# A change to a kernel

A Trainium2 kernel in raw Bass. Each change is traced through the code before it is run; then its result is given, and at the end why.

## The inputs

From the reference program:

~~~python
D_MODEL = 1024
BATCH = 1
SEQ = 256
DEPTH = 1
D_MIX = D_MODEL
D_CONV = D_MIX // 2
D_RET = D_MIX - D_CONV
N_RET_HEADS = 4
RET_HEAD_DIM = D_RET // N_RET_HEADS
CONV_WIDTH = 31
CHUNK = 128
D_FF = ((8 * D_MODEL // 3 + 255) // 256) * 256
D_PLE = 256
ROPE_BASE = 10000.0
EPS = 1e-6
D_IN = 2 * D_CONV + 4 * D_RET
GRID_W = 64
MEM_LEN = 256
HG_HEADS = 8
HG_DIM = 128
HG_WIDTH = HG_HEADS * HG_DIM
HG_CHUNK = 64
NA_HEADS = 8
NA_DIM = 64
NA_WIDTH = NA_HEADS * NA_DIM
NA_KH = 8
NA_KW = 16
CA_HEADS = 4
CA_DIM = 128
CA_WIDTH = CA_HEADS * CA_DIM
N_BRANCH = 3
D_FF_2 = 2816
CONV_W = 3
F_FLOOR = 1e-12
MASK_NEG = -1e30
IN_SIZES = (HG_WIDTH,) * 5 + (NA_WIDTH,) * 3 + (CA_WIDTH,) + (D_MODEL,) * N_BRANCH
IN_COLS = sum(IN_SIZES)
_drawn_inputs = setup_inputs
def setup_inputs(seed=0):
    out = dict(first_inputs(seed))
    for name, value in second_inputs(seed + 1).items():
        if name != "x":
            out[name + "_2"] = value
    return out
def setup_inputs(seed=0):
    import zlib
    import numpy as np
    out = dict(_drawn_inputs(seed))
    spreads = {}
    factors = {'mix_pre_norm': 4.206,
     'conv_dw_b': 4.367,
     'conv_ln_w': 7.924,
     'conv_ln_b': 8.0,
     'mix_post_norm': 7.139,
     'ffn_pre_norm': 7.204,
     'ffn_post_norm': 8.0,
     'ple_post_norm': 27.666,
     'norm_mix_2': 8.0,
     'hg_gnorm_2': 8.0,
     'na_rpb_2': 33.574,
     'mem_norm_2': 21.428,
     'norm_ffn_2': 19.438,
     'conv_b_2': 39.753,
     'norm_final_2': 21.562}
    for name, (base, spread) in spreads.items():
        noise = np.random.default_rng([zlib.crc32(name.encode()), seed]).standard_normal(out[name].shape)
        drawn = base * np.exp(spread * noise) if base else spread * noise
        out[name] = __import__('jax').numpy.asarray(drawn.astype(out[name].dtype))
    for name, factor in factors.items():
        out[name] = (out[name] * factor).astype(out[name].dtype)
    return out
~~~

## The kernel

This version passes the check below. Parts that the changes do not touch are left out, as marked.

~~~python
from contextlib import ExitStack
import numpy as np
import concourse.bass as bass
from concourse import mybir
P = 128
D = 1024
S = 256
KT = D // P
DC = 512
DFF = 2816
FT = DFF // P
CW = 31
SHARED = 16
EPS = 1e-6
# ... lines 15 to 19 left out
UNITS = 4
UB = 8
# ... lines 22 to 62 left out
        before = [m for m in RING if m < n and b in filled_banks(m) + read_banks(m)]
# ... lines 64 to 93 left out
STAT = {name: n for n, (name, _) in enumerate(STATS)}
ROOTS = [name for name, _ in STATS if name != "ln_mean"]
SQ_BEFORE = {name: sum(c for _, c in STATS[:n]) for n, (name, _) in enumerate(STATS)}
# ... lines 97 to 102 left out
GAINS = ("mix_pre", "mem", "mix_post", "ffn_pre", "ffn_post", "ple_post", "mix2", "ffn2", "final")
TOKEN_NORMS = [("mix_pre", 0), ("mix_pre", 1), ("mem", 0), ("mem", 1),
               ("mix_post", 0), ("ffn_pre", 0), ("mix_post", 1), ("ffn_pre", 1), ("ffn_post", 0), ("ffn_post", 1),
               ("ple_post", 0), ("ple_post", 1), ("mix2", 0), ("mix2", 1),
               ("ffn2", 0), ("ffn2", 1), ("final", 0), ("final", 1)]
NORM = {key: n for n, key in enumerate(TOKEN_NORMS)}
# ... lines 109 to 114 stand in the diff
def lo_count(u, who):
    return sum(1 for e in LO_ENGINE[:u + 1] if e == who)
def ahead_target(n):
    return min(NUNITS, FIRST_BLOCK[n] // UB + UNITS)
def split_target(n):
    return min(NUNITS, (FIRST_BLOCK[n + 1] - 1) // UB + UNITS)
def behind_target(n):
    return min(NUNITS, FIRST_BLOCK[n + 1] // UB + UNITS)
def freed_count(n, who):
    return sum(1 for f in FILLS[:n + 1] if f[3] == who)
def program(nc, x_tok, mem_tok, pt, wstream, wproj, vecs, gains, consts, rope_tab, decay_tab, rpb, out, toep):
    ctx = ExitStack()
    with ctx:
        def sb(name, shape):
            return ctx.enter_context(nc.sbuf_tensor(name, [P] + shape, F32))
        def sem(name):
            return ctx.enter_context(nc.semaphore(name))
# ... lines 132 to 134 left out
        def place(name, shape, dt=F32, offset=None):
            size = int(np.prod(shape)) * 4
            if offset is None:
                offset = top[0]
                top[0] += (size + 31) // 32 * 32
            assert offset + size <= base + 4 * SBUF_WORDS, (name, offset + size - base)
            return nc.alloc_sbuf_tensor_at(name, [P] + shape, dt, offset=offset)
        w_hi = place("w_hi", [UNITS, UB, P], R32)
        w_lo = place("w_lo", [UNITS, UB, P], R32)
        h_both = place("h", [KT, 2, S], R32)
        h = h_both[:].rearrange("p k b s -> p b k s")
        arena = (top[0] + 127) // 128 * 128
        top[0] = arena + 1024 * ARENA_KIB
        raw = place("raw", [RAW, 16, P])
        x = place("x", [2, D])
        y = place("y", [KT, S])
        sq = place("sq", [KT, S])
# ... lines 152 to 157 stand in the diff
        spare = place("spare", [16])
        gate_tmp = place("gate_tmp", [2, 2, S])
        prod_tmp = place("prod_tmp", [2, S])
        mem_k = place("mem_k", [CA, S])
        mem_v = place("mem_v", [2, DC])
        lb = place("lb", [6, 16])
        soft = place("soft", [2, 3, 2])
# ... lines 165 to 170 stand in the diff
        k_raw = at(13, "k_raw", RET, S)
        v_ret = at(17, "v_ret", 2, DC)
        g_ret = at(21, "g_ret", RET, S)
        o_ret = at(25, "o_ret", RET, S)
        s_ret = at(29, "s_ret", RET, 384)
# ... lines 176 to 181 left out
        diag = at(67, "diag", CW, P)
        mem = at(25, "mem", 2, D)
        mix = at(35, "mix", 2, KT, S, dt=R32)
        ff = at(0, "ff", 2, FT, S, dt=R32)
        w_ple = at(9, "w_ple", 2, D)
# ... lines 187 to 193 stand in the diff
        k_fb = at(16, "k_fb", 2, HG, S)
        q_bf = at(32, "q_bf", 2, HG, S)
        k_f, k_b, q_b, q_f = k_fb[:, 0], k_fb[:, 1], q_bf[:, 0], q_bf[:, 1]
        v_hg = at(48, "v_hg", 2, D)
        st_hg = at(56, "st_hg", HG, 4 * P)
# ... lines 199 to 216 left out
        y_tok = y[:].rearrange("p a s -> p (a s)").rearrange("p (t d) -> p t d", t=2)
        q_tok = sq[:].rearrange("p a s -> p (a s)").rearrange("p (t d) -> p t d", t=2)
# ... lines 219 to 222 left out
        acc = ctx.enter_context(nc.psum_tensor("acc", [P, 2, D], F32))
        acc4 = acc[:].rearrange("p t (b a s) -> p (t b) a s", b=2, a=2)
        sc = [acc[:, i // 2, 512 * (i % 2):512 * (i % 2) + 512] for i in range(4)]
        mix_keys = sem("mix_keys")
        load_x = [sem(f"load_x{i}") for i in range(2)]
# ... lines 228 to 230 left out
        load_gain = {name: sem("load_gain_" + name) for name in GAINS}
# ... lines 232 to 248 left out
        mean_ready = sem("mean_ready")
        dev_ready = sem("dev_ready")
        e_ready = sem("e_ready")
        t_full = sem("t_full")
# ... lines 253 to 261 left out
        gate_done = sem("gate_done")
        sq_ready = sem("sq_ready")
        stat_done = sem("stat_done")
        root_done = sem("root_done")
# ... lines 266 to 271 stand in the diff
        diag_conv = sem("diag_conv")
        diag_out = sem("diag_out")
        rope_ready = sem("rope_ready")
        sc_done = sem("sc_done")
# ... lines 276 to 310 left out
        out_ready = sem("out_ready")
# ... lines 312 to 326 left out
        def wait_summed(eng, name, j):
            eng.wait_ge(summed, WIDE_FILLS.index((name, j)) + 1)
        def flat(b):
            return b[:].rearrange("p a s -> p (a s)")
        def first_unit(name):
            return FIRST_BLOCK[fi(name)] // UB
        def end_unit(name):
            return FIRST_BLOCK[fi(name) + 1] // UB
        def wait_sum(eng, name, tt):
            if tt == 0:
                eng.wait_ge(acc_done, SUMS.index(name) + 1)
# ... lines 338 to 344 stand in the diff
        def gate_slot(name, j):
            return (freed_count(fi(name, j), "dve") - 1) % 2
        def wait_gate_slot(eng, name, j):
            d = freed_count(fi(name, j), "dve") - 1
# ... lines 349 to 366 left out
        def unit_of_raw(u):
            return raw[:, (u // 2) % RAW, UB * (u % 2):UB * (u % 2) + UB]
        def as_f32(v):
            return v.bitcast(F32)
        def partners(first, b):
            n = first.shape[-1] * (first.shape[1] if len(first.shape) == 3 else 1)
            return bass.AP(tensor=first.tensor, offset=first.offset,
                           ap=[first.ap[0], [2 * b, n // (2 * b)], [HG * S + b, 2], [1, b]])
        block = ctx.enter_context(nc.Block())
        @block.sync
        def _(sp):
# ... lines 378 to 387 stand in the diff
                        c = lo_count(2 * (n - RAW) + 1, who)
                        if c:
                            sp.wait_ge(lo_ready[who], c)
                if n == FIRST_BLOCK[fi("mhg", 1)] // 16:
                    sp.wait_ge(toep_row, 16)
                    sp.wait_ge(level_ready, 1 + len(LEVELS))
                    for half in range(2):
                        for hd in range(NA):
                            off = (hd * 15 + 5 - half) * P
                            src = bass.AP(tensor=toep.tensor, offset=toep.offset + off, ap=[[1, 64], [P, 6], [1, 64]])
                            sp.dma_start(toep_t[64 * half:64 * half + 64, hd].rearrange("p (d c) -> p d c", c=64),
                                         src).then_inc(toep_load, 16)
                sp.dma_start(raw[:, n % RAW], wstream[n]).then_inc(slot_ready[n % RAW], 16)
                if n == 0:
                    sp.dma_start(vec[:], vecs).then_inc(load_params, 16)
                    sp.dma_start(con[:, P:3 * P], consts[:, P:3 * P]).then_inc(load_params, 16)
                if n == 1:
                    sp.dma_start(mem[:], mem_tok).then_inc(load_mem, 16)
                    load_row("mem")
                if n == 6:
                    sp.dma_start(rope[:], rope_tab).then_inc(load_side, 16)
                    sp.dma_start(decay[:], decay_tab).then_inc(load_side, 16)
                    sp.dma_start(con[:, 3 * P:], consts[:, 3 * P:]).then_inc(load_side, 16)
                if n == FIRST_BLOCK[fi("wout")] // 16 + 2:
                    sp.wait_ge(sc_done, SC_RO + RET)
                    sp.dma_start(p_in[:], pt).then_inc(load_ple, 16)
                    sp.dma_start(w_ple[:], wproj).then_inc(load_ple, 16)
                if n == FIRST_BLOCK[fi("wout")] // 16 + 3:
                    sp.wait_ge(diag_conv, 5)
                    load_row("mix_post")
                    load_row("ffn_pre")
                if n == FIRST_BLOCK[fi("ff", 4)] // 16:
                    sp.wait_ge(pe_step, fill_step(fi("ff", 0)))
# ... lines 421 to 423 left out
                if n == FIRST_BLOCK[fi("wout2")] // 16:
                    sp.wait_ge(pe_step, fill_step(fi("mca", 3)))
                    load_row("ffn2")
                if n == FIRST_BLOCK[fi("up", 4)] // 16:
                    sp.wait_ge(pe_step, fill_step(fi("up", 0)))
                    load_row("final")
            for p in range(4):
                tt, half = divmod(p, 2)
                sp.wait_ge(out_ready, p + 1)
                sp.dma_start(out[:, tt, 512 * half:512 * half + 512], y_tok[:, tt, 512 * half:512 * half + 512]
                             ).then_inc(stored, 16)
            sp.wait_ge(stored, 64)
        @block.gpsimd
        def _(pool):
            chain = [0]
            def link(ins):
                chain[0] += 1
                ins.then_inc(pool_chain, 1)
                return chain[0]
# ... lines 443 to 450 left out
            def feed(target):
                for u in range(fed[0], target):
                    if LO_ENGINE[u] == "pool":
                        pool.wait_ge(hi_ready, u + 1)
                        nc.gpsimd.tensor_tensor(w_lo[:, u % UNITS], unit_of_raw(u), as_f32(w_hi[:, u % UNITS]),
                                                ALU.subtract).then_inc(lo_ready["pool"], 1)
                fed[0] = max(fed[0], target)
            feed(ahead_target(fi("mhg", 1)))
            pool.wait_ge(toep_load, 16 * 2 * NA)
            for half in range(2):
# ... lines 461 to 470 left out
                pool.wait_ge(toep_sel, half + 1)
            feed(NUNITS)
        @block.scalar
        def _(act):
            A = nc.scalar.activation
            chain = [0]
            fed = [0]
            def feed(target):
                for u in range(fed[0], target):
                    if u % 2 == 0:
                        act.wait_ge(slot_ready[(u // 2) % RAW], 16 * (u // 2 // RAW + 1))
                    if u >= UNITS:
                        act.wait_ge(pe_step, unit_step(u - UNITS))
                    nc.scalar.copy(w_hi[:, u % UNITS], unit_of_raw(u)).then_inc(hi_ready, 1)
                fed[0] = max(fed[0], target)
            def mean_square(name, tt, src, spare_out):
                n = NORM[name, tt]
                A(spare_out, src, ACT.Square, scale=1.0 / 32.0, accum_out=sums[:, 0, n:n + 1]).then_inc(mean_ready, 1)
            def deviation(name, tt):
                n = NORM[name, tt]
                act.wait_ge(mean_ready, n + 1)
                A(sums[:, 1, n:n + 1], sums[:, 0, n:n + 1], ACT.Sqrt, bias=eps[:, 0:1]).then_inc(dev_ready, 1)
            def sum_squares(stage, name, tt):
                wait_sum(act, stage, tt)
                mean_square(name, tt, acc[:, tt], q_tok[:, tt])
                deviation(name, tt)
            def x_squares(stage, name, tt):
# ... lines 498 to 503 stand in the diff
            def feed_next(stage, count):
                feed(end_unit(stage) + count)
            def root(name, n=S):
                act.wait_ge(stat_done, STAT[name] + 1)
                if STAT[name]:
                    act.wait_ge(stat_read, STAT[name])
                A(std[:, 0:n], st[:, 0:n], ACT.Sqrt, bias=eps[:, 0:1]).then_inc(root_done, 1)
            def prime(func):
                prime.count += 1
                A(spare[:, prime.count:prime.count + 1], spare[:, 0:1], func)
            prime.count = 0
            def level_keys(i):
                b = LEVELS[i]
                act.wait_ge(level_ready, i + 1)
                for half in range(2):
                    dst = k_mix[half].rearrange("p a s -> p (a s)").rearrange("p (n two b) -> p n two b", two=2, b=b)
                    nc.scalar.copy(dst, partners(k_f[:, 4 * half:4 * half + 4], b)).then_inc(mix_keys, 1)
# ... lines 521 to 529 left out
            def copy_fill(name, j, dst, func=None, view=None):
                wait_fill(name, j)
                src = bank(name, j)[:]
                if func is None:
                    nc.scalar.copy(dst, src).then_inc(freed["act"], 1)
                else:
                    A(dst, src, func).then_inc(freed["act"], 1)
            act.wait_ge(eps_ready, 2)
            prime(ACT.Sqrt)
            for tt in range(2):
                act.wait_ge(load_x[tt], 16)
# ... lines 541 to 553 left out
            def build_diag(group, t):
                for w in range(8 * group, min(8 * group + 8, CW)):
                    A(diag[:, w], mat("ident"), ACT.Identity, scale=col("dw_w", 4 * w + t)).then_inc(diag_ready, 1)
            for j in range(4):
                wait_fill("conv", j)
                wait_gate_slot(act, "conv", j)
                A(gate_tmp[:, gate_slot("conv", j), 0], bank("conv", j)[:, 1], ACT.Sigmoid).then_inc(gate_done, 1)
                build_diag(j, 2)
            act.wait_ge(lb_exp, 1)
            A(lb[:, 1], lb[:, 0], ACT.Exp).then_inc(lb_exp, 1)
# ... lines 564 to 567 left out
            for g in range(4):
                act.wait_ge(diag_conv, g + 1)
                if g == 3:
                    A(conv_y[:, 2], sc[3][:, 0:S], ACT.Identity, bias=col("dw_b", 2)).then_inc(diag_out, 1)
# ... lines 572 to 580 left out
            for hd in range(RET):
                act.wait_ge(sc_done, SC_RO + hd + 1)
                A(sq[:, 4 + hd], sc[hd][:, 0:S], ACT.Square).then_inc(ret_squares, 1)
                nc.scalar.copy(o_ret[:, hd], sc[hd][:, 0:S]).then_inc(o_copied, 1)
            for hd in range(RET):
                act.wait_ge(ret_stat, hd + 1)
                A(ret_inv[:, hd], sc[hd][:, 0:S], ACT.Sqrt, bias=eps[:, 0:1]).then_inc(ret_root, 1)
            act.wait_ge(conv_ready, 2)
            A(sq[:, 0:4], conv_y[:], ACT.Square).then_inc(sq_ready, 1)
# ... lines 590 to 596 left out
            for j in range(4):
                A(conv_y[:, j], conv_y[:, j], ACT.Silu, bias=col("ln_b", j), scale=col("ln_w", j)).then_inc(mix_full, 1)
# ... lines 599 to 624 left out
            for j in range(23):
                if j < 22:
# ... lines 627 to 629 left out
                    A(gate_tmp[:, gate_slot("ff", j), 0], bank("ff", j)[:, 0], ACT.Silu).then_inc(gate_done, 1)
# ... lines 631 to 646 left out
            def ple_gate(tt):
                wait_sum(act, "ple", tt)
                A(y_tok[:, tt], acc[:, tt], ACT.Sigmoid).then_inc(gate_done, 1)
# ... lines 650 to 676 left out
            for stage, f, k in (("hff", f_f, k_f), ("hfb", f_b, k_b)):
                for j in range(4):
                    wait_fill(stage, j)
                    A(f[:, 2 * j:2 * j + 2], bank(stage, j)[:], ACT.Sigmoid)
                    A(k[:, 2 * j:2 * j + 2], bank(stage, j)[:], ACT.Sigmoid, scale=-1.0).then_inc(freed["act"], 1)
# ... lines 682 to 686 left out
            def cross():
                prime(ACT.Sqrt)
                for g in range(4):
                    act.wait_ge(sc_done, SC_CROSS + g + 1)
                    nc.scalar.copy(st_hg[:, 2 * g:2 * g + 2, P:3 * P],
                                   sc[g][:].rearrange("p (a b) -> p a b", a=2)).then_inc(st_cross, 1)
            def hg_outputs():
                for g in range(5):
                    if g < 4:
                        act.wait_ge(sc_done, SC_HGO + g + 1)
                        o = sc[g][:].rearrange("p (a b) -> p a b", a=2)
                        A(hg_sq[:, 2 * g:2 * g + 2], o, ACT.Square).then_inc(hg_squares, 1)
                        nc.scalar.copy(o_hg[:, 2 * g:2 * g + 2], o).then_inc(o_copied, 1)
                    if g:
                        act.wait_ge(hg_stat, g)
                        A(hg_sq[:, 2 * g - 2:2 * g], sc[g - 1][:].rearrange("p (a b) -> p a b", a=2), ACT.Sqrt,
                          bias=eps[:, 0:1]).then_inc(hg_root, 1)
# ... lines 704 to 722 left out
            def att_exp(a):
                act.wait_ge(logits_ready, a + 1)
                for t in range(2):
                    if HEADS[a][0] == "na":
                        src, scale = probs[:, a % 2, t * S:t * S + S], 1.0
                    else:
                        src, scale = sc[a % 2][:, t * S:t * S + S], float(P) ** -0.5
                    ins = A(probs[:, a % 2, t * S:t * S + S], src, ACT.Exp, bias=soft[:, a % 2, 0, t:t + 1],
                            scale=scale, accum_out=soft[:, a % 2, 1, t:t + 1])
                ins.then_inc(exp_ready, 1)
            def att_turn(a):
# ... lines 734 to 736 left out
                nc.scalar.copy(probs_t[:, a % 2], sc[2][:]).then_inc(pt_ready, 1)
            def att_out(a):
# ... lines 739 to 742 left out
                if kind == "ca":
                    nc.scalar.copy(o_ca[:, 0, i], sc[3][:, 0:S]).then_inc(o_att, 1)
                else:
                    nc.scalar.copy(o_na[:, 0, i // 2], sc[3][:, 0:S]).then_inc(o_att, 1)
# ... lines 747 to 757 left out
            for i, (name, j) in enumerate(MERGE_FILLS):
                wait_fill(name, j)
                wait_gate_slot(act, name, j)
                A(gate_tmp[:, gate_slot(name, j), 0], bank(name, j)[:, 0], ACT.Tanh, scale=0.5).then_inc(gate_done, 1)
                if i >= 17:
                    merge_split(i - 17)
                att_slot(i + 1)
# ... lines 765 to 775 stand in the diff
            for j in range(24):
                if j < 22:
                    wait_fill("up", j)
                    wait_summed(act, "up", j)
                    if j >= 2:
                        act.wait_ge(up_full, j - 1)
                    for i in range(2):
                        ins = A(gate_tmp[:, j % 2, i], bank("up", j)[:, i], ACT.Identity,
                                bias=col("conv_b", 22 * i + j), scale=col("conv_w", 44 + 22 * i + j))
                    ins.then_inc(up_lin, 1)
                if 1 <= j <= 22:
                    i = j - 1
                    wait_read(act, "up", i)
                    A(gate_tmp[:, i % 2, 0], gate_tmp[:, i % 2, 0], ACT.Gelu_apprx_tanh).then_inc(gelu_done, 1)
                if j >= 2:
                    act.wait_ge(up_full, j - 1)
                    nc.scalar.copy(ff[:, 0, j - 2], prod_tmp[:, j % 2]).then_inc(f_hi, 1)
# ... lines 793 to 799 stand in the diff
            chain = [0]
            def link(ins):
                chain[0] += 1
                ins.then_inc(dve_chain, 1)
                return chain[0]
            def after(n):
                dve.wait_ge(dve_chain, n)
            def over(v, n):
                return v.unsqueeze(1).to_broadcast([P, n, S])
            def root(name, dst, n=S):
                dve.wait_ge(root_done, ROOTS.index(name) + 1)
# ... lines 811 to 813 left out
            def feed(target):
                for u in range(fed[0], target):
                    if LO_ENGINE[u] == "dve":
                        dve.wait_ge(hi_ready, u + 1)
                        V.tensor_tensor(w_lo[:, u % UNITS], unit_of_raw(u), as_f32(w_hi[:, u % UNITS]),
                                        ALU.subtract).then_inc(lo_ready["dve"], 1)
                fed[0] = max(fed[0], target)
# ... lines 821 to 826 left out
            def feed_next(stage, count):
                feed(end_unit(stage) + count)
            def wait_gain(name):
                dve.wait_ge(load_gain[name], 16)
            def inverse(name, tt):
                n = NORM[name, tt]
                dve.wait_ge(dev_ready, n + 1)
                after(link(V.reciprocal(sums[:, 2, n:n + 1], sums[:, 1, n:n + 1])))
                return sums[:, 2, n:n + 1]
            def sum_scaled(name, tt):
                dve.wait_ge(mean_ready, NORM[name, tt] + 1)
                return link(V.tensor_tensor(y_tok[:, tt], acc[:, tt], gain[name][:], ALU.mult))
            def post_add(name, tt, scaled):
                r = inverse(name, tt)
                after(scaled)
                V.scalar_tensor_tensor(out=x[:, tt], in0=y_tok[:, tt], scalar=r, in1=x[:, tt], op0=ALU.mult,
                                       op1=ALU.add).then_inc(x_ready, 1)
            def x_normed(stage, name, tt, signal):
                dve.wait_ge(x_ready, 2 * SUMS.index(stage) + tt + 1)
                normed(x, name, tt, signal)
            def normed(src, name, tt, signal):
# ... lines 848 to 855 stand in the diff
                                ALU.subtract).then_inc(freed["dve"], 1)
            def wait_gate(count):
                dve.wait_ge(gate_done, count)
# ... lines 859 to 870 stand in the diff
            V.tensor_tensor(lb[:, 0], logits, logits, ALU.subtract).then_inc(lb_exp, 1)
            seen, tap_of = [0] * 4, [0, 0, CW, SHARED]
            def tap(j):
                w = tap_of[j]
                tap_of[j] = w + 1
                src = conv_in[:, j, w:w + S]
                weight = col("dw_w", w * 4 + j)
                if w == (SHARED if j == 3 else 0):
                    seen[j] = link(V.tensor_scalar(conv_y[:, j], src, weight, col("dw_b", j), ALU.mult, ALU.add))
                    return
                after(seen[j])
                ins = V.scalar_tensor_tensor(out=conv_y[:, j], in0=src, scalar=weight, in1=conv_y[:, j],
                                             op0=ALU.mult, op1=ALU.add)
# ... lines 884 to 894 left out
            for j in range(4):
# ... lines 896 to 898 left out
                V.tensor_tensor(conv_in[:, j, CW - 1:], bank("conv", j)[:, 0], gate_tmp[:, gate_slot("conv", j), 0],
                                ALU.mult).then_inc(freed["dve"], 1)
                if j == 1:
                    wait_gain("mem")
# ... lines 903 to 908 left out
            def rope_of(i, t):
# ... lines 910 to 917 left out
                V.tensor_tensor(t[:], rope_a[:], rope_b[:], ALU.add).then_inc(rope_ready, 1)
# ... lines 919 to 929 left out
            V.tensor_scalar(lb[:, 5], lb[:, 4], -1.0, 1.0, ALU.mult, ALU.add).then_inc(lb_ready, 1)
# ... lines 931 to 937 left out
            for hd in range(RET):
                dve.wait_ge(sc_done, SC_RET + hd + 1)
                V.tensor_tensor(s_ret[:, hd], sc[hd][:, 0:384], decay[:, hd], ALU.mult).then_inc(s_ready, 1)
# ... lines 941 to 946 left out
            def ret_gate(g):
                after(ret_norm.done)
                o = o_ret[:, 2 * g:2 * g + 2]
                V.tensor_tensor(o, o, g_ret[:, 2 * g:2 * g + 2], ALU.mult).then_inc(ret_full, 1)
# ... lines 951 to 957 left out
            V.tensor_tensor(conv_y[:, 3], conv_y[:, 3], st[:, S:2 * S], ALU.add).then_inc(diag_out, 1)
# ... lines 959 to 964 left out
            V.tensor_copy(rstd[:, S:2 * S], st[:, 0:S]).then_inc(stat_read, 1)
            dve.wait_ge(stat_read, STAT["ln_mean"] + 1)
            V.tensor_tensor(conv_y[:], conv_y[:], over(rstd[:, S:2 * S], 4), ALU.subtract).then_inc(conv_ready, 1)
# ... lines 968 to 971 left out
            V.tensor_tensor(conv_y[:], conv_y[:], over(rstd[:, 0:S], 4), ALU.mult).then_inc(conv_ready, 1)
# ... lines 973 to 976 left out
            wait_gain("mix_post")
            wait_gain("ffn_pre")
            scaled = sum_scaled("mix_post", 0)
# ... lines 980 to 982 left out
            scaled = sum_scaled("mix_post", 1)
# ... lines 984 to 996 left out
            def add_halves(name, j):
                dve.wait_ge(pe_step, fill_step(fi(name, j)))
                b = wide(name, j)
                V.tensor_reduce(bank(name, j), b.rearrange("p i a s -> p i s a"), AX.X, ALU.add).then_inc(summed, 1)
            dve.wait_ge(toep_zero, 16)
            for j in range(23):
                if j < 22:
# ... lines 1004 to 1009 left out
                    V.tensor_tensor(prod_tmp[:, j % 2], bank("ff", j)[:, 1], gate_tmp[:, gate_slot("ff", j), 0],
                                    ALU.mult).then_inc(freed["dve"], 1)
# ... lines 1012 to 1014 left out
            wait_gain("ffn_post")
            scaled = sum_scaled("ffn_post", 0)
# ... lines 1017 to 1020 left out
            scaled = sum_scaled("ffn_post", 1)
# ... lines 1022 to 1027 left out
            wait_gain("ple_post")
            wait_gain("mix2")
            def ple_product(tt):
# ... lines 1031 to 1033 left out
                V.tensor_tensor(q_tok[:, tt], y_tok[:, tt], ple_p[:, tt], ALU.mult).then_inc(e_ready, 1)
                dve.wait_ge(e_ready, tt + 1)
                return link(V.tensor_tensor(y_tok[:, tt], q_tok[:, tt], gain["ple_post"][:], ALU.mult))
            scaled = [ple_product(0)]
# ... lines 1038 to 1058 left out
            for d, (stage, f, k, q) in enumerate((("hff", f_f, k_f, q_f), ("hfb", f_b, k_b, q_b))):
                for j in range(4):
                    feed_fill(stage, j)
                    wait_read(dve, stage, j)
# ... lines 1063 to 1067 left out
                    for t in (2 * j, 2 * j + 1):
                        c = d * 8 + t
                        scaled = link(V.tensor_scalar(k[:, t], k[:, t], lb[:, 5, c:c + 1], None, ALU.mult))
# ... lines 1071 to 1078 left out
                    ins = V.tensor_tensor(q[:, two], q_s[:, two], f[:, two], ALU.mult)
            ins.then_inc(level_ready, 1)
            dve.wait_ge(level_ready, 1)
            def masks(i):
                for g in range(4):
# ... lines 1084 to 1089 left out
                    for a in range(2):
                        src = sc[g][:, a * 256:a * 256 + 256].rearrange("p (b c) -> p b c", b=2)
                        ins = V.copy_predicated(dst[:, 4 * a:4 * a + 4:3], m2, src)
                    ins.then_inc(st_mask, 1)
            def grow(i):
# ... lines 1095 to 1108 left out
                V.tensor_tensor(ba[:, :, 0:1], ba[:, :, 0:1], bb_[:, :, 0:1], ALU.mult).then_inc(level_ready, 1)
                dve.wait_ge(level_ready, i + 2)
            for e, (name, j) in enumerate(SIDE_FILLS):
# ... lines 1112 to 1115 left out
                if e == CROSS_AFTER:
                    gated = []
                    for g in range(6):
# ... lines 1119 to 1124 left out
                        if 1 <= g < 5:
# ... lines 1126 to 1131 left out
                            V.tensor_tensor(o, o, root_g, ALU.mult).then_inc(hg_out, 1)
# ... lines 1133 to 1135 left out
            def att_logits(a):
# ... lines 1137 to 1142 left out
                if HEADS[a][0] == "na":
# ... lines 1144 to 1151 left out
                    src, scale = probs[:, par], -1.0
                else:
                    src, scale = sc[par][:], -float(P) ** -0.5
                n = link(V.tensor_reduce(soft[:, par, 0], src.rearrange("p (t j) -> p t j", t=2), AX.X, ALU.max))
                after(n)
                V.tensor_scalar(soft[:, par, 0], soft[:, par, 0], scale, None, ALU.mult).then_inc(logits_ready, 1)
# ... lines 1158 to 1165 left out
            def att_lo(a):
# ... lines 1167 to 1172 left out
                V.tensor_tensor(o[:, 1, t], sc[3][:, 0:S], as_f32(o[:, 0, t]), ALU.subtract).then_inc(att_ready, 1)
# ... lines 1174 to 1180 left out
            for i, (name, j) in enumerate(MERGE_FILLS):
# ... lines 1182 to 1188 left out
                if name == "mhg":
                    V.scalar_tensor_tensor(out=merged[:, j], in0=gv, scalar=1.0, in1=yv, op0=ALU.add,
                                           op1=ALU.mult).then_inc(freed["dve"], 1)
                else:
# ... lines 1193 to 1196 left out
                    V.scalar_tensor_tensor(out=prod_tmp[:, i % 2], in0=gv, scalar=1.0, in1=yv, op0=ALU.add,
                                           op1=ALU.mult).then_inc(freed["dve"], 1)
# ... lines 1199 to 1201 left out
                    ins = V.tensor_tensor(merged[:, j], merged[:, j], prod_tmp[:, i % 2], ALU.add)
                    if name == "mna":
                        ins.then_inc(merge_full, 1)
                    else:
                        added[i] = link(ins)
# ... lines 1207 to 1212 left out
            merge_lo(7)
            feed(end_unit("wout2"))
            wait_gain("ffn2")
            def half_added(tt):
                wait_sum(dve, "wout2", tt)
# ... lines 1218 to 1226 stand in the diff
            turned_lo("wout2", 2)
            turned_lo("wout2", 3)
            feed_next("wout2", 4)
            for j in range(24):
                if j < 22:
                    add_halves("up", j)
                    feed_behind("up", j)
                    dve.wait_ge(up_lin, j + 1)
                    b = bank("up", j)
                    for i in range(2):
                        t = gate_tmp[:, j % 2, i]
                        ct = 22 * i + j
                        n = link(V.scalar_tensor_tensor(out=t[:, 1:S], in0=b[:, i, 0:S - 1], scalar=col("conv_w", ct),
                                                        in1=t[:, 1:S], op0=ALU.mult, op1=ALU.add))
                    for i in range(2):
                        t = gate_tmp[:, j % 2, i]
                        ct = 22 * i + j
                        if i == 0:
                            after(n)
                        ins = V.scalar_tensor_tensor(out=t[:, 0:S - 1], in0=b[:, i, 1:S], scalar=col("conv_w", 88 + ct),
                                                     in1=t[:, 0:S - 1], op0=ALU.mult, op1=ALU.add)
# ... lines 1248 to 1250 left out
                if 1 <= j <= 22:
                    i = j - 1
                    dve.wait_ge(gelu_done, i + 1)
                    if i >= 2:
                        dve.wait_ge(ff_ready, 22 + i - 1)
                    V.tensor_tensor(prod_tmp[:, i % 2], gate_tmp[:, i % 2, 0], gate_tmp[:, i % 2, 1], ALU.mult
# ... lines 1257 to 1266 stand in the diff
            at_block = [0]
            PASSES = ((0, 0), (0, 1), (1, 0))
            def take(count=1):
                b = at_block[0]
                at_block[0] += count
                u = b // UB
                if b % UB == 0:
                    pe.wait_ge(lo_ready[LO_ENGINE[u]], lo_count(u, LO_ENGINE[u]))
                if count == 1:
                    return [w[:, u % UNITS, b % UB] for w in (w_hi, w_lo)]
                return [w[:, u % UNITS, b % UB:b % UB + count].rearrange("p a b -> p (a b)") for w in (w_hi, w_lo)]
            def step(ins, end):
                if end in STEP:
                    ins.then_inc(pe_step, 1)
# ... lines 1281 to 1289 left out
            def tile_out(dst, src, kts=KT, ready=None, turn=0):
                for n in range(kts):
                    kt = (n + turn) % kts
# ... lines 1293 to 1313 left out
            def token_pair(name, j, src, between=None):
                b = open_fill(name, j)
                start = at_block[0]
                ws = [take(2) for _ in range(KT)]
                for tt in range(2):
                    for kt in range(KT):
                        if between is not None and (tt, kt) in between:
                            between[tt, kt]()
                        for i, (wa, xa) in enumerate(PASSES):
                            last = mm(b[:, tt], src[:, xa, kt, tt * P:tt * P + P], ws[kt][wa],
                                      start=kt == 0 and i == 0, stop=kt == KT - 1 and i == 2)
                        if tt == 1:
                            step(last, start + 2 * kt + 2)
            def wait_turned(name, k):
                pe.wait_ge(freed["dve"], freed_count(fi(name + "_x", k), "dve"))
# ... lines 1329 to 1341 stand in the diff
                    t = (4 * q + c) * P
                    last = nc.tensor.transpose(b[:, c * P:c * P + P], src[:, tt, t:t + P], mat("ident"))
                last.then_inc(t_turned, 1)
            def stream(name, src, kts, ready, head=0, tail=4, ahead_of=None):
                first = first_unit(name)
# ... lines 1347 to 1353 stand in the diff
                            turn(ahead_of[place_in_order][0], k, x)
                    u = first + i
                    if 0 in tts:
                        pe.wait_ge(lo_ready[LO_ENGINE[u]], lo_count(u, LO_ENGINE[u]))
                    for tt in tts:
                        ready(i, tt)
                        for p, (a, b) in enumerate(((0, 0), (0, 1), (1, 0))):
                            w = (w_hi, w_lo)[a]
                            for g in range(2):
                                last = mm(acc[:, tt, 512 * g:512 * g + 512], src(b, i, tt),
                                          w[:, u % UNITS, 4 * g:4 * g + 4].rearrange("p a b -> p (a b)"),
                                          start=i == 0 and p == 0, stop=i == kts - 1 and p == 2)
                        if tt == 0 and i == kts - 1:
                            last.then_inc(acc_done, 1)
# ... lines 1368 to 1384 stand in the diff
            for j in range(4):
                pair("qk", j, h)
            def conv_taps(out, t, first, end, signal):
                for w in range(first, end):
                    if w % 8 == 0:
                        pe.wait_ge(diag_ready, CW * (t - 2) + min(w + 8, CW))
                    last = mm(out, diag[:, w], conv_in[:, t, w:w + S], start=w == first, stop=w == end - 1)
# ... lines 1392 to 1396 left out
            conv_taps(sc[3][:, 0:S], 2, 0, CW, True)
# ... lines 1398 to 1415 left out
            for hd in range(RET):
                pe.wait_ge(ret_squares, hd + 1)
                pe.wait_ge(o_copied, hd + 1)
                mm(sc[hd][:, 0:S], mat("m128"), sq[:, 4 + hd], start=True, stop=True).then_inc(ret_stat, 1)
            wait_turned("mem", 3)
# ... lines 1421 to 1444 left out
            def proj(k):
                b = flat(open_fill("proj", k))
                tt, half = divmod(k, 2)
# ... lines 1448 to 1462 left out
            def ff_kt(first, wide_name):
                def ready(i, tt):
                    if i == 0 and tt == 1:
                        wait_summed(pe, wide_name, 20)
                    if tt == 0:
                        pe.wait_ge(ff_ready, first + i + 1)
# ... lines 1469 to 1618 left out
            for i, (name, j) in enumerate(MERGE_FILLS):
                b = open_fill(name, j)
                tile_out(b[:, 0], h)
                if name == "mhg":
                    tile_out(b[:, 1], o_hg_s, ready=lambda kt: pe.wait_ge(hg_split, kt // 2 + 1))
# ... lines 1624 to 1641 left out
def host_layout(inputs):
# ... lines 1643 to 1658 left out
    def add(*tiles):
# ... lines 1660 to 1702 left out
    half = P // 2
# ... lines 1704 to 1729 left out
def kernel(**inputs):
# ... lines 1731 to 1736 left out
    toep = nc.dram_tensor("toep", (NA * 15, P), F32, kind="Internal").ap()
# ... lines 1738 to 1741 left out
~~~

## The check

Each version is built for the chip and then run in the instruction-level simulator with its race detector on. The run must end, and the outputs must be finite and agree with the reference within bounds. A version can fail by a data race, a semaphore race, a deadlock, NaN or inf, wrong values, a read of memory that it has not written, or a refusal by the build. The simulator fills memory that was never written with NaN and refuses most reads of bytes that still belong to an earlier tile. The race detector takes semaphore waits and drains, with what follows from them, as order. Queue order serves between TensorE's matmuls and transposes, except in the row-tile case below; on another engine it does not order a compute instruction's write after an earlier compute instruction's read, whatever the distance. It also counts as data races, when nothing orders them, two engines on one PSUM bank and 32-partition quadrant, reads included; two matmuls from different row tiles of one tiling mode into one bank and quadrant; and two Pool instructions in which different Q7 cores both read or both write the same 16 partitions, the cores being counted from each operand's start partition. A wait on an engine's compute instruction covers its earlier compute instructions. Most reads of SBUF or PSUM bytes last written under another tensor's name are refused, padding included.

## Change 1, to the kernel above

~~~diff
--- before.py
+++ after.py
@@ -109,6 +109,13 @@
 SUMS = ("wout", "down", "ple", "wout2", "down2")
 NORMED = ("first", "mem", "wout", "ple", "wout2")
 TURNS = ("first", "mem", "wout", "down", "ple", "wout2")
+BY_HALF = ("first", "wout2")
+HALVED = ("wout2", "down2")
+def turned_part(name, k):
+    if name in BY_HALF:
+        q, tt = divmod(k, 2)
+        return tt, q
+    return divmod(k, 2)
 CONST = {"ident": 0, "m512": P, "m128": 2 * P, "mask": 3 * P}
 LEVELS = [1, 2, 4, 8, 16, 32, 64]
 NCONST = 3 * P + len(LEVELS) * P
@@ -152,6 +159,7 @@
         vec = place("vec", [NVEC])
         con = place("con", [NCONST])
         rstd = place("rstd", [2 * S])
+        part = place("part", [len(HALVED), 4])
         std = place("std", [S])
         sums = place("sums", [3, len(TOKEN_NORMS)])
         eps = place("eps", [1])
@@ -165,6 +173,7 @@
         def at(kib, name, *shape, dt=F32):
             assert 1024 * kib + 4 * np.prod(shape) <= 1024 * ARENA_KIB, name
             return place(name, list(shape), dt, offset=arena + int(1024 * kib))
+        pre_row = at(41, "pre_row", D)
         conv_in = at(0, "conv_in", 4, CW - 1 + S)
         conv_y = at(5, "conv_y", 4, S)
         q_raw = at(9, "q_raw", RET, S)
@@ -187,7 +196,7 @@
         p_in = at(17, "p_in", 2, S)
         ple_p = at(75, "ple_p", 2, D)
         gain = {name: at(kib, "gain_" + name, D)
-                for name, kib in (("mix_pre", 41), ("mem", 45), ("mix_post", 67), ("ffn_pre", 71), ("ffn_post", 44), ("ple_post", 67), ("mix2", 71),
+                for name, kib in (("mem", 45), ("mix_post", 67), ("ffn_pre", 71), ("ffn_post", 44), ("ple_post", 67), ("mix2", 71),
                                   ("ffn2", 80), ("final", 72))}
         f_f = at(0, "f_f", HG, S)
         f_b = at(8, "f_b", HG, S)
@@ -266,6 +275,12 @@
         eps_ready = sem("eps_ready")
         stat_read = sem("stat_read")
         x_ready = sem("x_ready")
+        x_half = sem("x_half")
+        acc_half = sem("acc_half")
+        part_ready = sem("part_ready")
+        part_eps = sem("part_eps")
+        ones_ready = sem("ones_ready")
+        pre_spread = sem("pre_spread")
         pad_ready = sem("pad_ready")
         conv_ready = sem("conv_ready")
         diag_ready = sem("diag_ready")
@@ -338,7 +353,7 @@
             else:
                 eng.wait_ge(pe_step, unit_step(end_unit(name) - 1))
         def turned_h(name, k, part):
-            tt, q = divmod(k, 2)
+            tt, q = turned_part(name, k)
             return (mem_n if name == "mem" else h)[:, part, 4 * q:4 * q + 4, tt * P:tt * P + P]
         def turned_bank(name, k):
             return flat(bank(name + "_x", k)).rearrange("p (c t) -> p c t", t=P)
@@ -378,10 +393,11 @@
             def load_row(name):
                 row = bass.AP(tensor=gains.tensor, offset=gains.offset + GAINS.index(name) * D, ap=[[0, P], [1, D]])
                 sp.dma_start(gain[name][:], row).then_inc(load_gain[name], 16)
+            row = bass.AP(tensor=gains.tensor, offset=gains.offset + GAINS.index("mix_pre") * D, ap=[[D, 1], [1, D]])
+            sp.dma_start(pre_row[0:1], row).then_inc(load_gain["mix_pre"], 16)
+            sp.dma_start(x[:, 0], x_tok[:, 0]).then_inc(load_x[0], 16)
             sp.dma_start(con[:, 0:P], consts[:, 0:P]).then_inc(load_ident, 16)
-            for tt in range(2):
-                sp.dma_start(x[:, tt], x_tok[:, tt]).then_inc(load_x[tt], 16)
-            load_row("mix_pre")
+            sp.dma_start(x[:, 1], x_tok[:, 1]).then_inc(load_x[1], 16)
             for n in range(NSLOTS):
                 if n >= RAW:
                     for who in ("dve", "pool"):
@@ -498,6 +514,21 @@
                 act.wait_ge(x_ready, 2 * SUMS.index(stage) + tt + 1)
                 mean_square(name, tt, x[:, tt], q_tok[:, tt])
                 deviation(name, tt)
+            def x_half_squares(stage, half):
+                h = HALVED.index(stage)
+                if half:
+                    act.wait_ge(x_ready, 2 * SUMS.index(stage) + 2)
+                else:
+                    act.wait_ge(x_half, h + 1)
+                c = slice(512 * half, 512 * half + 512)
+                n = NORM[{"wout2": "ffn2", "down2": "final"}[stage], 1]
+                total = sums[:, 0, n:n + 1] if half else part[:, h, 0:1]
+                A(q_tok[:, 1, c], x[:, 1, c], ACT.Square, scale=1.0 / 32.0, accum_out=total
+                  ).then_inc(mean_ready if half else part_ready, 1)
+                if half:
+                    act.wait_ge(mean_ready, n + 1)
+                    act.wait_ge(part_eps, h + 1)
+                    A(sums[:, 1, n:n + 1], total, ACT.Sqrt, bias=part[:, h, 1:2]).then_inc(dev_ready, 1)
             def turned_hi(stage, k):
                 act.wait_ge(t_turned, 4 * TURNS.index(stage) + k + 1)
                 nc.scalar.copy(turned_h(stage, k, 0), turned_bank(stage, k)).then_inc(t_hi, 1)
@@ -765,11 +796,13 @@
             merge_split(7)
             prime(ACT.Sqrt)
             feed(end_unit("wout2"))
+            feed_next("wout2", 1)
             x_squares("wout2", "ffn2", 0)
+            x_half_squares("wout2", 0)
+            turned_hi("wout2", 0)
+            x_half_squares("wout2", 1)
+            turned_hi("wout2", 1)
             feed_next("wout2", 2)
-            turned_hi("wout2", 0)
-            x_squares("wout2", "ffn2", 1)
-            turned_hi("wout2", 1)
             turned_hi("wout2", 2)
             turned_hi("wout2", 3)
             feed_next("wout2", 4)
@@ -793,7 +826,8 @@
             prime(ACT.Sqrt)
             feed(end_unit("down2"))
             x_squares("down2", "final", 0)
-            x_squares("down2", "final", 1)
+            x_half_squares("down2", 0)
+            x_half_squares("down2", 1)
         @block.vector
         def _(dve):
             V = nc.vector
@@ -848,8 +882,23 @@
                 r = inverse(name, tt)
                 for half in range(2):
                     c = slice(512 * half, 512 * half + 512)
-                    V.scalar_tensor_tensor(out=y_tok[:, tt, c], in0=src[:, tt, c], scalar=r, in1=gain[name][:, c],
+                    g = acc[:, 0, c] if name == "mix_pre" else gain[name][:, c]
+                    V.scalar_tensor_tensor(out=y_tok[:, tt, c], in0=src[:, tt, c], scalar=r, in1=g,
                                            op0=ALU.mult, op1=ALU.mult).then_inc(signal, 1)
+            def half_summed(stage, half):
+                h = HALVED.index(stage)
+                if half:
+                    wait_sum(dve, stage, 1)
+                else:
+                    dve.wait_ge(acc_half, h + 1)
+                c = slice(512 * half, 512 * half + 512)
+                scale = 0.5 if stage == "wout2" else 1.0
+                V.scalar_tensor_tensor(out=x[:, 1, c], in0=acc[:, 1, c], scalar=scale, in1=x[:, 1, c], op0=ALU.mult,
+                                       op1=ALU.add).then_inc(x_ready if half else x_half, 1)
+            def half_eps(stage):
+                h = HALVED.index(stage)
+                dve.wait_ge(part_ready, h + 1)
+                V.tensor_scalar(part[:, h, 1:2], part[:, h, 0:1], EPS, None, ALU.add).then_inc(part_eps, 1)
             def turned_lo(stage, k):
                 dve.wait_ge(t_hi, 4 * TURNS.index(stage) + k + 1)
                 V.tensor_tensor(turned_h(stage, k, 1), turned_bank(stage, k), as_f32(turned_h(stage, k, 0)),
@@ -859,12 +908,16 @@
             gates = [0]
             V.memset(spare[:, 0:1], 1.0).then_inc(eps_ready, 1)
             V.memset(eps[:], EPS).then_inc(eps_ready, 1)
-            wait_gain("mix_pre")
+            V.memset(rstd[0:1, 0:P], 1.0).then_inc(ones_ready, 1)
+            dve.wait_ge(pre_spread, 1)
             for tt in range(2):
                 dve.wait_ge(load_x[tt], 16)
                 normed(x, "mix_pre", tt, t_full)
-            for k in range(4):
-                turned_lo("first", k)
+            turned_lo("first", 0)
+            turned_lo("first", 1)
+            feed(1)
+            turned_lo("first", 2)
+            turned_lo("first", 3)
             feed(ahead_target(0))
             dve.wait_ge(load_params, 32)
             logits = vec[:, VEC["lb"]:VEC["lb"] + 16]
@@ -1218,9 +1271,11 @@
                 V.scalar_tensor_tensor(out=x[:, tt], in0=acc[:, tt], scalar=0.5, in1=x[:, tt], op0=ALU.mult,
                                        op1=ALU.add).then_inc(x_ready, 1)
             half_added(0)
+            feed_next("wout2", 1)
+            half_summed("wout2", 0)
             x_normed("wout2", "ffn2", 0, t_full)
-            half_added(1)
-            feed_next("wout2", 1)
+            half_eps("wout2")
+            half_summed("wout2", 1)
             turned_lo("wout2", 0)
             x_normed("wout2", "ffn2", 1, t_full)
             turned_lo("wout2", 1)
@@ -1257,10 +1312,25 @@
                                     ).then_inc(up_full, 1)
             feed(end_unit("down2"))
             wait_gain("final")
-            for tt in range(2):
-                wait_sum(dve, "down2", tt)
-                V.tensor_tensor(x[:, tt], x[:, tt], acc[:, tt], ALU.add).then_inc(x_ready, 1)
-                x_normed("down2", "final", tt, out_ready)
+            wait_sum(dve, "down2", 0)
+            V.tensor_tensor(x[:, 0], x[:, 0], acc[:, 0], ALU.add).then_inc(x_ready, 1)
+            x_normed("down2", "final", 0, out_ready)
+            scaled = []
+            for half in range(2):
+                c = slice(512 * half, 512 * half + 512)
+                half_summed("down2", half)
+                if half == 0:
+                    half_eps("down2")
+                if half:
+                    dve.wait_ge(x_ready, 2 * SUMS.index("down2") + 2)
+                else:
+                    dve.wait_ge(x_half, HALVED.index("down2") + 1)
+                scaled.append(link(V.tensor_tensor(y_tok[:, 1, c], x[:, 1, c], gain["final"][:, c], ALU.mult)))
+            r = inverse("final", 1)
+            for half in range(2):
+                c = slice(512 * half, 512 * half + 512)
+                after(scaled[half])
+                V.tensor_scalar(y_tok[:, 1, c], y_tok[:, 1, c], r, None, ALU.mult).then_inc(out_ready, 1)
         @block.tensor
         def _(pe):
             mm = nc.tensor.matmul
@@ -1329,13 +1399,13 @@
             def h_turned(name):
                 def ready(kt):
                     if kt % 4 == 0:
-                        wait_turned(name, 2 + kt // 4)
+                        wait_turned(name, 1 + kt // 2 if name in BY_HALF else 2 + kt // 4)
                 return ready
             def turn(name, k, src):
                 b = flat(open_fill(name + "_x", k))
-                tt, q = divmod(k, 2)
+                tt, q = turned_part(name, k)
                 if name in NORMED:
-                    pe.wait_ge(t_full, 4 * NORMED.index(name) + k + 1)
+                    pe.wait_ge(t_full, 4 * NORMED.index(name) + 2 * tt + q + 1)
                 else:
                     pe.wait_ge(x_ready, 2 * SUMS.index(name) + tt + 1)
                 for c in range(4):
@@ -1347,7 +1417,9 @@
                 assert at_block[0] == UB * first
                 order = [(i, (tt,)) for tt in range(2) for i in range(head)]
                 order += [(i, (0, 1)) for i in range(head, kts - tail)]
-                order += [(i, (tt,)) for tt in range(2) for i in range(kts - tail, kts)]
+                order += [(i, (0,)) for i in range(kts - tail, kts)]
+                last_units = range(kts - 3 if name in HALVED else kts, kts)
+                order += [(i, (1,)) for i in range(kts - tail, kts) if i not in last_units]
                 for place_in_order, (i, tts) in enumerate(order):
                     if ahead_of is not None and place_in_order in ahead_of:
                         for k in ahead_of[place_in_order][1]:
@@ -1368,17 +1440,35 @@
                     if 1 in tts:
                         at_block[0] += UB
                         step(last, at_block[0])
+                for g in range(2):
+                    for i in last_units:
+                        u = first + i
+                        for p, (a, b) in enumerate(((0, 0), (0, 1), (1, 0))):
+                            w = (w_hi, w_lo)[a]
+                            last = mm(acc[:, 1, 512 * g:512 * g + 512], src(b, i, 1),
+                                      w[:, u % UNITS, 4 * g:4 * g + 4].rearrange("p a b -> p (a b)"),
+                                      start=False, stop=i == kts - 1 and p == 2)
+                        if g:
+                            at_block[0] += UB
+                            step(last, at_block[0])
+                    if g == 0 and name in HALVED:
+                        last.then_inc(acc_half, 1)
             def wait_stat(name):
                 if STAT[name]:
                     pe.wait_ge(stat_read, STAT[name])
             def warm(n, where):
                 for _ in range(4 * n):
                     mm(where, mat("ident"), mat("ident"), start=True, stop=True)
+            pe.wait_ge(ones_ready, 1)
+            pe.wait_ge(load_gain["mix_pre"], 16)
+            for half in range(2):
+                last = mm(sc[half][:], rstd[0:1, 0:P], pre_row[0:1, 512 * half:512 * half + 512], start=True, stop=True)
+            last.then_inc(pre_spread, 1)
             pe.wait_ge(load_ident, 16)
-            warm(5, sc[0][:, 0:P])
+            warm(4, sc[2][:, 0:P])
             for k in range(4):
                 turn("first", k, y_tok)
-            warm(1, sc[0][:, 0:P])
+            warm(1, sc[2][:, 0:P])
             pe.wait_ge(load_params, 32)
             for j in range(4):
                 pair("conv", j, h, ready=h_turned("first"))
~~~

### Trace

1. Hunks in diff order.
 - Globals: `BY_HALF`, `HALVED`, `turned_part`.
 - SBUF: `part` [2,4] is new. `pre_row` sits at arena KiB 41, and `gain["mix_pre"]` leaves that spot.
 - Semaphores: `x_half`, `acc_half`, `part_ready`, `part_eps`, `ones_ready`, `pre_spread`.
 - `turned_h` maps k through `turned_part`.
 - SP: one row goes to `pre_row[0:1]`, and the x and ident loads are reordered.
 - ACT: `x_half_squares` is added, and the wout2 and down2 sequences are reordered.
 - DVE: `normed` reads its mix_pre gain from `acc[:, 0, c]`. `half_summed` and `half_eps` are new. The start, wout2 and down2 sequences change.
 - PE: `h_turned`, `turn` and `stream` change (last three units by column half), a K=1 spread is added, and warm-up moves to `sc[2]`.

2. Gain spread. DVE writes `rstd[0:1, 0:P]` with `ones_ready`; PE waits for it and for `load_gain["mix_pre"]` at 16. Two fp32 matmuls, stationary [1,128] and moving [1,512], fill `sc[0]` and `sc[1]`, one 2 KiB bank each, both with start=True. That is 1.0 times the gain on all 128 partitions. Only partition 0 of `rstd` and `pre_row` is read, and both are written under those names. `pre_spread` sits on the second matmul; the Trainium skill (TensorE) says matmuls complete in program order, so it covers the first.

3. Can anything hit banks 0 and 1 while DVE reads them? `warm(4, sc[2][:, 0:P])` goes to bank 2 and the transposes to the fill ring. Turn k=3 waits `t_full` 4, which follows both normed tokens, so later PE writes to `sc[0]` are ordered. ACT's initial spare output stands in lines left out. The old warm-up wrote `sc[0]` without waiting on ACT. In `normed`, in0 is SBUF and in1 PSUM: a single PSUM tensor input, which is legal.

4. Reuse of `rstd` and KiB 41..45. DVE passes `pre_spread` before any later `rstd` write. Anything previously ordered after DVE's read of the old gain is now also ordered after PE's read, because that DVE instruction follows `pre_spread`. This one is closed by `dve.wait_ge(pre_spread, 1)`.

5. Turn order for "first". k=0,1,2,3 gives (tt,q) = (0,0),(1,0),(0,1),(1,1), and the waits `2 * tt + q + 1` are 1, 3, 2, 4. DVE raises `t_full` in the order tt0q0, tt0q1, tt1q0, tt1q1, so each value matches its data. For the other names 2*tt+q equals k. `turned_h` uses the same map for hi and lo. The reader at kt=0 needs q0 of both tokens, k=0 and 1, and waits index 1; at kt=4 it waits index 3.

6. Does DVE's `feed(1)` before `turned_lo("first", 2)` stall? It may wait `hi_ready` 1. ACT needs `slot_ready` for that and perhaps its `turned_hi` calls; those need PE turns, which need `t_full`, already raised. Acc takes four banks, and these turns use ring banks outside it. ACT's order in lines 541 to 553 is unseen, but DVE raises all four `t_full` before any lo. No cycle shows.

7. `stream` for wout2 (taking kts=8, tail=4). Order: units 0..3 with both tokens, units 4..7 with tt=0, then unit 4 with tt=1. Then g=0 over units 5,6,7 and g=1 over 5,6,7. `acc_done` is still on tt=0, i=7. `at_block` stands at 8*(first+5) before the last loop and advances by 8 per unit only under g=1, so `step` sees the same ends in the same order. start=False continues groups opened at i=0, and stop falls on i=7, p=2. Each g has its own bank, so no start clears another group. For 22 units (down2) the last loop covers 19,20,21.

8. The last loop has no `lo_ready` wait and no `ready(i, 1)`. The tt=0 tail pass over the same units already waited `lo_ready` and called `ready(i, 0)`. The printed `ff_kt` acts on tt=1 only at i=0, which is outside the last units. The wout2 callback is not printed; its call for the same unit with tt=0 has run.

9. `acc_half` is raised on the g=0 last matmul, which carries no step increment: once per halved stream, values 1 and 2. DVE then reads bank 2 while PE writes bank 3. `half_summed(…, 1)` waits `unit_step(end-1)`, reached only at the g=1 end. No bank is shared.

10. Weight refill. ACT's `feed_next("wout2", 1)` rewrites the slot of unit end-4 after `pe_step` for it. That unit's tt=1 pass precedes the last loop, so the wait can be met without DVE. DVE's `feed_next("wout2", 1)` then gets `hi_ready`. ACT's `feed_next(…, 2)` needs unit end-3, stepped in g=1, which waits on nothing from ACT or DVE.

11. wout2 interlock, x_ready offset 6. DVE: x_ready 7, feed, x_half 1, normed tt0 (needs dev_ready from `x_squares`), `half_eps` (needs part_ready 1), x_ready 8, lo 0, normed tt1, lo 1. ACT: squares 0, half 0 on x_half 1 raising part_ready, hi 0 on turn 0 (t_full 1 of the stage), half 1 on x_ready 8 and part_eps 1, hi 1 on turn 1 (t_full 3). DVE's lo 0 needs hi 0, which precedes half 1 on ACT. DVE's normed tt1 needs dev_ready from half 1, which does not need lo 0. hi 1 follows normed tt1 and lo 1 follows hi 1. No cycle.

12. Statistics. Half 0 accumulates the mean square of 512 columns at scale 1/32 into `part[:, h, 0]`; DVE adds EPS into `part[:, h, 1]`. ACT computes Sqrt(half 1 + half 0 + EPS). The total equals the old mean plus EPS. `mean_ready` receives one increment for this norm, so the n+1 counts hold. `h` is local to these functions.

13. Old accesses. `x[:, 1]` is rewritten for down2 after DVE's own ffn2 reads: those raised `t_full`, PE's turns waited on it, and `acc_half` 2 comes later. ACT's earlier reads precede `dev_ready`, which DVE waited on. `q_tok[:, 1, c]` now waits `x_half`, a DVE instruction later than DVE's previous uses and `dev_ready` waits.

14. down2 end. x_ready 9 and normed tt0 give out_ready 1, 2. Half 0: x_half 2, half_eps 2, product of x and gain. Half 1: x_ready 10, product. Then `inverse`, and two in-place scales behind `after(scaled[half])` raise out_ready 3 and 4, in the order the stores p=2 and p=3 expect. ACT half 1 has part_eps 2 from DVE before DVE reaches `inverse`. The write to `y_tok[:, 1]` follows PE's turn reads through `acc_half`.

15. Space: `part` adds 32 bytes per partition. The total cannot be formed from the printed lines, but the growth is tiny.

16. Weighing. No fault follows from the printed lines. The riskiest new access is DVE reading `acc[:, 1, 0:512]` while PE still streams; it is closed by separate banks and `last.then_inc(acc_half, 1)`. Next is the PSUM gain, closed by `pre_spread` and the move to `sc[2]`. What remains is ACT's unseen start order and other unseen users of the turn order. The forecast is a pass.

Verdict before the run: it passes the check (chance of passing: 83 in 100).

### Result

The version passed the check. It also gave the right result on a Trainium2 chip.

## Why change 1 passed

A near version deadlocked:

~~~text
DeadlockException: Deadlock detected!
simulate(): machine quiescent with 12 timeline(s) still parked — deadlock:
  Core 0: DVE is stuck at I-4187 (EventSemaphore, just before kernel.py:865): x_ready (Sem155) is 8 and must be >= 9. Everything found on this core that adds to it has run; DVE I-4185 (TensorTensor, kernel.py:1314) is the last in program order.
  Core 0: ACT is stuck at I-2456 (Activation, kernel.py:504): x_ready (Sem155) is 8 and must be >= 9. Everything found on this core that adds to it has run; DVE I-4185 (TensorTensor, kernel.py:1314) is the last in program order.
[cut]
~~~

From that version to this one:

~~~diff
--- before.py
+++ after.py
@@ -517,5 +517,8 @@
             def x_half_squares(stage, half):
                 h = HALVED.index(stage)
-                act.wait_ge(x_half, 2 * h + half + 1)
+                if half:
+                    act.wait_ge(x_ready, 2 * SUMS.index(stage) + 2)
+                else:
+                    act.wait_ge(x_half, h + 1)
                 c = slice(512 * half, 512 * half + 512)
                 n = NORM[{"wout2": "ffn2", "down2": "final"}[stage], 1]
@@ -892,5 +895,5 @@
                 scale = 0.5 if stage == "wout2" else 1.0
                 V.scalar_tensor_tensor(out=x[:, 1, c], in0=acc[:, 1, c], scalar=scale, in1=x[:, 1, c], op0=ALU.mult,
-                                       op1=ALU.add).then_inc(x_half, 1)
+                                       op1=ALU.add).then_inc(x_ready if half else x_half, 1)
             def half_eps(stage):
                 h = HALVED.index(stage)
@@ -1275,6 +1278,5 @@
             half_summed("wout2", 1)
             turned_lo("wout2", 0)
-            dve.wait_ge(x_half, 2)
-            normed(x, "ffn2", 1, t_full)
+            x_normed("wout2", "ffn2", 1, t_full)
             turned_lo("wout2", 1)
             turned_lo("wout2", 2)
@@ -1320,5 +1322,8 @@
                 if half == 0:
                     half_eps("down2")
-                dve.wait_ge(x_half, 3 + half)
+                if half:
+                    dve.wait_ge(x_ready, 2 * SUMS.index("down2") + 2)
+                else:
+                    dve.wait_ge(x_half, HALVED.index("down2") + 1)
                 scaled.append(link(V.tensor_tensor(y_tok[:, 1, c], x[:, 1, c], gain["final"][:, c], ALU.mult)))
             r = inverse("final", 1)
~~~

The easiest thing to break was the count on `x_ready`. Waits use absolute values, `2 * SUMS.index(stage) + tt + 1`, so each stage must add exactly two. Splitting token 1 of wout2 and down2 gives two writes of x, but only one may count. The line that keeps this is `op1=ALU.add).then_inc(x_ready if half else x_half, 1)`. Before wout2 the count is 6; `half_added(0)` makes 7 and `half_summed("wout2", 1)` makes 8. The down2 add on `x[:, 0]` makes 9, which `x_normed("down2", "final", 0, out_ready)` and ACT's `x_squares("down2", "final", 0)` both need. The second down2 half makes 10.

The near version sent both halves to `x_half`, so wout2 ended at 7 and the down2 add, DVE I-4185, gave 8. Its message says just that: DVE I-4187 and ACT I-2456 need 9, and everything found that adds has run. Its wout2 waits for token 1 had moved to `x_half`, so that stage passed and the shortage appeared one stage later. Here the half 1 waits are back on `x_ready`, at 8 and 10, while half 0 uses `x_half` at 1 and 2. The rule, a wait needs enough increments, comes from the code and the message.

The trace in hindsight. Steps 11 and 14 decided it: they count x_ready 7 and 8 in wout2, 9 and 10 in down2, and x_half 1 and 2, all right on recount. One sentence of step 5 is false: "For the other names 2*tt+q equals k" does not hold for wout2, which is also in `BY_HALF`; there k=1 waits for 3 and k=2 for 2. Step 11 uses the right value, t_full 3 for turn 1, so the verdict is not touched. Step 16 ranked the split PSUM read and the gain spread as riskiest and did not single out the x_ready count that the near run broke. Step 6 rested on ACT's start order, which is left out; step 8 on unprinted callbacks, and step 7 on kts=8 and head=0 taken for wout2. The pass settles the doubt of step 6 for this build, and the chip run gave the right result too.

To carry over. When one counted write is split into halves and waits use absolute values per stage, check that exactly one half still raises the old semaphore, and follow that count into the next stage that waits on it.
